# A change to a kernel

A Trainium2 kernel in raw Bass. Each change is traced through the code before it is run; then its result is given, and at the end why.

## The inputs

From the reference program:

~~~python
D_MODEL = 1024
BATCH = 1
SEQ = 256
DEPTH = 4
N_MIXERS = 3
N_A = (DEPTH + 2) // 3
N_B = (DEPTH + 1) // 3
N_C = DEPTH // 3
BLOCK = 128
N_META = 16
PAD = BLOCK - N_META
NEG = -1e30
DEEPNORM_ALPHA = (2.0 * DEPTH) ** 0.25
DEEPNORM_BETA = (8.0 * DEPTH) ** -0.25
LN_EPS = 1e-5
RMS_EPS = 1e-6
FOX_HEADS = 16
FOX_HEAD_DIM = 64
FOX_GATE_BIAS = 4.0
SWA_Q_HEADS = 16
SWA_KV_HEADS = 2
SWA_HEAD_DIM = 64
WINDOW = 128
ROPE_THETA = 500000.0
ROPE_DIM = SWA_HEAD_DIM // 4
MLA_HEADS = 16
MLA_Q_LORA = 384
MLA_KV_LORA = 256
MLA_NOPE = 64
MLA_ROPE = 32
MLA_V = 64
MLA_ROPE_THETA = 10000.0
D_FF = 2816
CONV_W = 3
kernel_name = "hybrid_fox_swa_mla_convffn_trunk"
~~~

The reference program's inputs, by name, type and shape:

~~~text
x: float32 [1, 256, 1024]
meta_tokens: float32 [16, 1024]
ln1_g: float32 [4, 1024]
ln1_b: float32 [4, 1024]
ln2_g: float32 [4, 1024]
ln2_b: float32 [4, 1024]
fox_w_in: float32 [2, 1024, 3088]
fox_b_f: float32 [2, 16]
fox_w_o: float32 [2, 1024, 1024]
swa_w_in: float32 [1, 1024, 1280]
swa_sinks: float32 [1, 16]
swa_w_o: float32 [1, 1024, 1024]
mla_w_a: float32 [1, 1024, 672]
mla_g_q: float32 [1, 384]
mla_g_kv: float32 [1, 256]
mla_w_uq: float32 [1, 384, 1536]
mla_w_ukv: float32 [1, 256, 2048]
mla_w_o: float32 [1, 1024, 1024]
ffn_w_in: float32 [4, 1024, 5632]
ffn_conv_w: float32 [4, 3, 5632]
ffn_conv_b: float32 [4, 5632]
ffn_w_out: float32 [4, 2816, 1024]
~~~

## The kernel

This version passes the check below. Parts that the changes do not touch are left out, as marked.

~~~python
from contextlib import ExitStack
import numpy as np
import concourse.bass as bass
from concourse import mybir
F32 = mybir.dt.float32
F32R = mybir.dt.float32r
ALU = mybir.AluOpType
ACT = mybir.ActivationFunctionType
P = 128
D = 1024
DC = D // P
SEQ = 256
N_META = 16
T = SEQ + N_META
# ... lines 15 to 19 left out
HEADS = 16
HD = 64
ROPE_DIM = HD // 4
WINDOW = 128
Q_LORA, KV_LORA, MLA_ROPE = 384, 256, 32
D_FF = 2816
FC = D_FF // P
FA = 13
SPLIT = (FA + 1) // 2
LAT = 8
UNIT = 8 * P
RING = 4
CENTER_DVE = 5
AHEAD = RING - 1
BANKS = 4
O_LEAD, O_LED = 2, 6
# ... lines 36 to 41 stand in the diff
PCOL = (0, P, 3 * P)
PW = PCOL[2] + T
TAIL = T - 2 * P
PT1, PT2, PTW = T, T + P + TAIL, T + P + 2 * TAIL
KINDS = tuple(("fox", "swa", "mla")[i % 3] for i in range(DEPTH))
K_ROWS = {"fox": HD + 1, "swa": HD, "mla": HD + MLA_ROPE}
SCALE = {"fox": HD ** -0.5, "swa": HD ** -0.5, "mla": (HD + MLA_ROPE) ** -0.5}
class Stage:
    def __init__(self, name, panels, units, body=None, banks=BANKS, shift=0):
# ... lines 51 to 74 stand in the diff
    return Stage(name, [[(3 * j + u, t, k) for u, t, k in one] for j in range(DC)], 3 * DC, 4)
# ... lines 76 to 82 stand in the diff
    u = p = 0
    layers = []
    for kind in KINDS:
        stages = {}
        for s in MIXER[kind] + FFN:
            stages[s.name] = (s, u, p)
            u += s.units
            p += len(s.panels)
        layers.append(stages)
    return layers, u, p
LAYERS, N_UNITS, _ = plan()
NEXT = [s for a, kind in enumerate(KINDS) for s in
# ... lines 95 to 110 left out
CONST, N_CONST = const_columns()
INITS = 8
def build_program(nc, x, weights, consts, out):
    with ExitStack() as ctx:
        def sb(name, shape, dt=F32):
            return ctx.enter_context(nc.sbuf_tensor(name, shape, dt))
        def sem(name):
            return ctx.enter_context(nc.semaphore(name))
        h_all = sb("h", [P, DC + 2, T])
        h, squares = h_all[:, 0:DC], h_all[:, DC:DC + 2]
        h_hi = sb("h_hi", [P, DC, ROW], F32R)[:, :, 0:T]
        h_lo = sb("h_lo", [P, DC, ROW], F32R)[:, :, 0:T]
        hid_hi = sb("hid_hi", [P, FA, ROW], F32R)[:, :, 0:T]
        hid_lo = sb("hid_lo", [P, FA, ROW], F32R)[:, :, 0:T]
        with nc.sbuf_tensor("keys", [P, HEADS, T], F32) as keys:
            pass
        hid2 = sb("hid2", [P, 2, FC - FA, ROW], F32R)[:, :, :, 0:T]
        queries = sb("queries", [P, HEADS, T])
        q_rope = sb("q_rope", [P, 4, T])
        v_tok = sb("v_tok", [P, 3, D])
        raw = [sb(f"raw{s}", [P, UNIT]) for s in range(RING)]
        w_hi = [sb(f"w_hi{s}", [P, UNIT], F32R) for s in range(RING)]
        w_lo = [sb(f"w_lo{s}", [P, UNIT], F32R) for s in range(RING)]
# ... lines 134 to 137 left out
        probs = sb("probs", [P, 4, PW])
        probs_t = sb("probs_t", [P, 2, PTW])
        stats = sb("stats", [P, 2, 2, 3])
        neg_sinks = sb("neg_sinks", [P, HEADS])
        sink_exp = sb("sink_exp", [P, 2, 3])
        rinv = sb("rinv", [P, 2, 3])
        y = sb("y", [P, 4, T])
        gated = sb("gated", [P, T])
# ... lines 146 to 151 stand in the diff
            return cst[0:rows, a:b]
        mean_sq, mean = y[:, 2, :], y[:, 3, :]
        ident, ones = c("ident"), c("ones")
        ln_par = c("ln").rearrange("p (n two k) -> p n two k", two=2, k=DC)
        conv_par = c("conv").rearrange("p (l j w) -> p l j w", l=DEPTH, w=4)
        gate_w = c("gate_w").rearrange("p (n k m) -> p n k m", n=2, k=DC)
        x_view = x.rearrange("k p t -> p k t")
        raw_landed = [sem(f"raw_landed{s}") for s in range(RING)]
        x_landed = [sem(f"x_landed{n}") for n in range(X_PARTS)]
        const_landed, out_stored = sem("const_landed"), sem("out_stored")
        hi_ready, lo_ready, w_used = sem("hi_ready"), sem("lo_ready"), sem("w_used")
        panel_done, bank_free = sem("panel_done"), sem("bank_free")
        init_done = sem("init_done")
        mean_done, mean_squared, mean_copied = sem("mean_done"), sem("mean_squared"), sem("mean_copied")
        sq_mean_done, var_done, std_done = sem("sq_mean_done"), sem("var_done"), sem("std_done")
        sums_added, centered = sem("sums_added"), sem("centered")
        squared, rescaled, norm_hi = sem("squared"), sem("rescaled"), sem("norm_hi")
        affine_done, h_ready, out_ready = sem("affine_done"), sem("h_ready"), sem("out_ready")
        taken, scored, masked = sem("taken"), sem("scored"), sem("masked")
        exped, normed, transposed = sem("exped"), sem("normed"), sem("transposed")
        pt_copied, mixed = sem("pt_copied"), sem("mixed")
        o_hi, o_split = sem("o_hi"), sem("o_split")
        v_turned, v_copied = sem("v_turned"), sem("v_copied")
# ... lines 175 to 182 stand in the diff
        class Own:
            def __init__(self, eng, s):
                self.eng, self.s, self.base, self.k = eng, s, 0, 0
                self.i, self.per, self.looping = 0, 0, False
            def turn(self, i, per, first=0):
                if not self.looping:
                    self.base += self.k
                self.i, self.per, self.k, self.looping = i, per, 0, True
# ... lines 191 to 195 left out
            def link(self, ins):
                ins.then_inc(self.s, 1)
                self.k += 1
                value = self.i * self.per + (self.off + self.k) if self.looping else self.base + self.k
                self.eng.wait_ge(self.s, value)
        def bank(p, n=BANKS):
            return ps[:, p % n, 0:T]
# ... lines 203 to 205 left out
        def v_t(m):
            return q_rope[:, m % 4, :]
# ... lines 208 to 212 left out
        def turns(eng, n, emit, first=0):
# ... lines 214 to 220 left out
        def _(sp):
# ... lines 222 to 228 left out
            def unit(u, s):
                sp.wait_ge(lo_ready, u - (RING - 1))
                src = weights[u] if isinstance(u, int) else weights[bass.ds(u, 1)].rearrange("a p n -> p (a n)")
# ... lines 232 to 243 left out
        def _(pe):
# ... lines 245 to 286 left out
            def gemm(layer, name, rhs, ready=None, after=None, lead=0, straight=False, led=0):
                s, u0, p0 = LAYERS[layer][name]
                t0 = LAST_FROM.get(name, 0) if layer == DEPTH - 1 else 0
                def turn(i):
                    for j in range(s.body):
                        if isinstance(i, int) and i == 0 and j < lead:
                            if j == 0:
                                leading_panels(s, u0, p0, rhs, ready, lead, t0, range(led, DC))
                        else:
                            panel(s, u0, p0, i, j, rhs, ready, t0)
                        if after is not None:
                            after(i, j)
                if straight:
                    for i in range(s.turns):
                        turn(i)
                elif lead:
                    turn(0)
                    turns(pe, s.turns, turn, first=1)
                else:
                    turns(pe, s.turns, turn)
# ... lines 307 to 310 left out
            def from_latent(first):
                return lambda k: (hid_hi[:, LAT + first + k, :], hid_lo[:, LAT + first + k, :])
# ... lines 313 to 317 left out
            def turn_value(m, where):
                b = ps[:, where]
                for ch in (2, 0, 1):
                    a, e = ch * P, min(T, (ch + 1) * P)
                    t = pe.transpose(b[0:e - a, ch * P:(ch + 1) * P], v_t(m)[:, a:e], ident)
                t.then_inc(v_turned, 1)
# ... lines 324 to 365 left out
            def mix(a, kind, m):
                pe.wait_ge(pt_copied, HEADS * a + 2 * m + 2)
                pe.wait_ge(o_split, PAIRS * a + m)
                for n, (t, lo, c0) in enumerate(((0, 0, 0), (1, P, PT1), (2, 2 * P, PT2))):
                    for s in range(2):
                        hn = 2 * m + s
                        col = (hn // 8 if kind == "swa" else hn) * HD
                        ins = pe.matmul(ps[HD * s:HD * s + HD, 6, lo:T], v_tok[:, t, col:col + HD],
                                        probs_t[:, s, c0:c0 + T - lo], start=n == 0, stop=n == 2)
                ins.then_inc(mixed, 1)
# ... lines 376 to 400 left out
            def lead_o(a, kind, ks):
                s, u0, p0 = LAYERS[a]["o"]
                t0 = LAST_FROM["o"] if a == DEPTH - 1 else 0
                leading_panels(s, u0, p0, from_first, lambda k: o_ready(a, kind, k), O_LEAD, t0, ks)
            n_swap = [0]
            n_fox = 0
            for a, kind in enumerate(KINDS):
# ... lines 408 to 462 left out
                elif kind == "swa":
                    perm = c("perm_swa")
                    gemm(a, "vk", from_h, nr, lead=2)
                    sq, uq, pq = LAYERS[a]["q"]
                    pv = LAYERS[a]["vk"][2]
                    first_swap = n_swap[0]
                    def swap(src, done, where=7):
                        pe.wait_ge(bank_free, done)
                        if n_swap[0] >= first_swap + 2:
                            pe.wait_ge(roped, n_swap[0])
                        pe.matmul(ps[:, where, 0:T], perm, src, start=True, stop=True).then_inc(swapped, 1)
                        n_swap[0] += 1
                    base = n_swap[0] + 1
                    for m in range(PAIRS + 2):
                        if m >= 2:
                            pe.wait_ge(roped, base + m - 1)
                            score_pair(a, kind, m - 2)
                        if m == 3:
                            pe.wait_ge(v_copied, n_v[0] + 1)
# ... lines 482 to 490 left out
                        if m == 0:
                            swap(q_rope[:, 0, :], pv + 2, 6)
                            turn_value(1, 4)
                        if m >= 3:
                            mix(a, kind, m - 3)
                        if m >= PAIRS:
                            lead_o(a, kind, (range(3, 4), range(5, O_LED))[m - PAIRS])
                    n_v[0] += 1
# ... lines 499 to 581 stand in the diff
                output(2 * a, "o", from_first, lambda k: o_ready(a, kind, k), after_o, O_LEAD, O_LED)
                gemm(a, "up", from_h, norm_ready(2 * a + 1), lead=3)
                output(2 * a + 1, "down", from_hidden, lambda k: pe.wait_ge(hid_ready, FC * a + k + 1))
        @block.scalar
        def _(act):
            own = Own(act, act_own)
            def split_hi(u):
                u, slot, rounds = u
                act.wait_ge(raw_landed[slot], rounds * 16)
                if not (isinstance(u, int) and u < RING):
                    act.wait_ge(w_used, u - (RING - 1))
                act.activation(w_hi[slot][:], raw[slot][:], ACT.Copy).then_inc(hi_ready, 1)
            def units_of(layer, name, i, j):
                s, u0, _ = LAYERS[layer][name]
                for u in s.new_units(j):
                    first = u0 + u + AHEAD
# ... lines 598 to 602 left out
            def gemm(layer, name, evac=None, links=0, straight=False):
                s, _, p0 = LAYERS[layer][name]
                def turn(i):
                    own.turn(i, links)
                    for j in range(s.body):
                        for u in units_of(layer, name, i, j):
                            split_hi(u)
                        if evac is not None:
                            evac(i, j, i * s.body + (p0 + j))
                if straight:
                    for i in range(s.turns):
                        turn(i)
                else:
                    turns(act, s.turns, turn)
                own.turned(s.turns)
            n_v = [0]
            def copy_value(m, where):
                act.wait_ge(v_turned, n_v[0] + m + 1)
                b = ps[:, where]
                act.activation(v_tok[0:16, 2, m * P:(m + 1) * P], b[0:16, 2 * P:3 * P], ACT.Copy)
                act.activation(v_tok[:, 0:2, m * P:(m + 1) * P],
                               b[:, 0:2 * P].rearrange("p (c n) -> p c n", c=2), ACT.Copy).then_inc(v_copied, 1)
            def exps(a, kind, hn):
# ... lines 626 to 629 left out
                if kind == "swa":
                    a0, _ = CONST["sinks"]
# ... lines 632 to 639 left out
            def copy_turned(a, hn):
                s = hn % 2
                act.wait_ge(transposed, HEADS * a + hn + 1)
                if hn >= 2:
                    act.wait_ge(mixed, PAIRS * a + hn // 2)
                act.activation(probs_t[:, s, 0:PT2], ps[:, 4 + s, 0:PT2], ACT.Copy)
                act.activation(probs_t[0:TAIL, s, PT2:PTW], ps[0:TAIL, 4 + s, PT2:PTW],
                               ACT.Copy).then_inc(pt_copied, 1)
# ... lines 648 to 650 left out
            def split_panel(a, name, j):
                for u in units_of(a, name, 0, j):
                    split_hi(u)
# ... lines 654 to 696 left out
            for a, kind in enumerate(KINDS):
# ... lines 698 to 721 left out
                    def take_q(m):
                        act.wait_ge(panel_done, pq + 2 * m + 1)
                        act.activation(queries[:, m, :], bank(pq + 2 * m, 2), ACT.Copy,
                                       scale=SCALE["fox"]).then_inc(taken, 1)
# ... lines 726 to 750 left out
                elif kind == "swa":
# ... lines 752 to 771 left out
                    n_v[0] += 1
                else:
                    pa = LAYERS[a]["a"][2]
                    g0 = CONST["rms_g"][0]
                    def open_latent(k):
                        act.wait_ge(panel_done, pa + k + 1)
                        if k >= 4:
                            act.wait_ge(lat_sum, k - 3)
# ... lines 780 to 818 stand in the diff
                out_hi(a, PAIRS - 1)
                output(2 * a, "o")
                pu = LAYERS[a]["up"][2]
                def silu(k, slot):
                    act.wait_ge(bank_free, k * 2 + (pu + 1 - 2 * FC * a))
                    act.activation(y[:, 2 * slot, :], y[:, 2 * slot, :], ACT.Silu).then_inc(silu_done, 1)
                def hidden_hi(k, dst):
                    act.wait_ge(gate_mul, k + 1)
                    act.activation(dst, gated[:], ACT.Copy).then_inc(hid_hi_done, 1)
                def up_turn(least):
                    def turn(i):
                        for j in range(4):
# ... lines 831 to 844 left out
                            act.wait_ge(panel_done, i * 4 + (pu + j + 1))
                            act.activation(y[:, j, :], bank(pu + j), ACT.Identity,
                                           scale=col(2), bias=col(3)).then_inc(conv_begun, 1)
# ... lines 848 to 855 left out
        def _(pool):
            own = Own(pool, pool_own)
            pool.memset(dec[:].bitcast(F32), 0.0).then_inc(init_done, 1)
            pool.memset(eps[:, 0:1], LN_EPS).then_inc(init_done, 1)
            pool.memset(eps[:, 1:2], RMS_EPS).then_inc(init_done, 1)
# ... lines 861 to 903 left out
        def _(dve):
            own = Own(dve, dve_own)
            copy = dve.tensor_copy
            def tt(out_, a_, b_, op):
                return dve.tensor_tensor(out_, a_, b_, op)
            def split_lo(u, slot):
                dve.wait_ge(hi_ready, u + 1)
                tt(w_lo[slot][:], raw[slot][:], w_hi[slot][:].bitcast(F32), ALU.subtract).then_inc(lo_ready, 1)
            def split_units(layer, name, i, j):
                s, u0, _ = LAYERS[layer][name]
                for u in s.new_units(j):
                    first = u0 + u + AHEAD
                    if isinstance(i, int) and i * s.body_units + first >= N_UNITS:
                        continue
                    split_lo(i * s.body_units + first, first % RING)
            def gemm(layer, name, evac, links=0, before=None, straight=False, late=None):
                s, u0, p0 = LAYERS[layer][name]
                def turn(i):
                    if links is not None:
                        own.turn(i, links)
                    for j in range(s.body):
# ... lines 925 to 935 left out
                        dve.wait_ge(panel_done, i * s.body + (p0 + j + 1))
# ... lines 937 to 946 left out
            def rope(qn, swap_no, cos, sin, dst, rows=P, where=7):
                tt(y[0:rows, 0, :], qn[0:rows], cos[0:rows], ALU.mult)
                dve.wait_ge(swapped, swap_no)
                own.link(tt(y[0:rows, 1, :], ps[0:rows, where, 0:T], sin[0:rows], ALU.mult))
                return tt(dst, y[0:rows, 0, :], y[0:rows, 1, :], ALU.add)
            def mask_scores(a, kind, hn):
                h0, s = HEADS * a, hn % 2
                mask = c("mask_window" if kind == "swa" else "mask_causal")
                dve.wait_ge(scored, h0 + hn + 1)
                for ch, (lo, hi) in enumerate(CHUNKS):
# ... lines 957 to 963 stand in the diff
            def normalise(a, kind, hn):
                h0, s = HEADS * a, hn % 2
                dve.wait_ge(exped, h0 + hn + 1)
                total = stats[:, s, 1, :]
                if kind == "swa":
                    own.link(tt(rinv[:, s, :], total, sink_exp[:, s, :], ALU.add))
                    total = rinv[:, s, :]
                own.link(dve.reciprocal(rinv[:, s, :], total))
                for ch, (lo, hi) in enumerate(CHUNKS):
                    pr = probs[0:hi - lo, hn % 4, PCOL[ch]:PCOL[ch] + hi]
                    ins = dve.tensor_scalar(pr, pr, rinv[0:hi - lo, s, ch:ch + 1], None, ALU.mult)
                ins.then_inc(normed, 1)
            def out_lo(a, m):
                dve.wait_ge(o_hi, PAIRS * a + m + 1)
                tt(hid_lo[:, m, :], ps[:, 6, 0:T], hid_hi[:, m, :].bitcast(F32), ALU.subtract).then_inc(o_split, 1)
            def output(n, stage):
# ... lines 980 to 989 left out
                def before(i, j):
# ... lines 991 to 997 left out
                def join(i, j, b, pn):
                    k = i * 4 + j
                    dve.scalar_tensor_tensor(h[:, k, :], h[:, k, :], ALPHA, b,
                                             ALU.mult, ALU.add).then_inc(bank_free, 1)
# ... lines 1002 to 1007 left out
                for k in range(CENTER_DVE):
                    ins = tt(h[:, k, :], h[:, k, :], ps[:, 5, 0:T], ALU.subtract)
# ... lines 1010 to 1031 left out
            for a, kind in enumerate(KINDS):
# ... lines 1033 to 1072 left out
                    def take_k(m):
                        dve.wait_ge(panel_done, pq + 2 * m + 2)
                        b = bank(pq + 2 * m + 1, 2)
                        copy(keys[:, m, :], b).then_inc(bank_free, 2)
# ... lines 1077 to 1089 left out
                elif kind == "swa":
                    cos, sin = c("cos_swa"), c("sin_swa")
                    pq = LAYERS[a]["q"][2]
                    def vk_evac(i, j, b, pn):
                        copy(v_t(1) if j == 0 else q_rope[:, 0, :], b).then_inc(bank_free, 1)
                    pv = LAYERS[a]["vk"][2]
                    split_units(a, "vk", 0, 0)
                    for j in range(2):
                        dve.wait_ge(panel_done, pv + j + 1)
                        vk_evac(0, j, bank(pv + j), pv + j)
                    split_units(a, "vk", 0, 1)
                    dve.wait_ge(bank_free, pv + 2)
                    n_swap += 1
                    n_v += 1
                    base = n_swap
                    def rope_keys():
                        own.link(rope(q_rope[:, 0, :], base, cos, sin, q_rope[:, 0, :], where=6))
                        for g in range(2):
                            for r in range(2):
                                ins = copy(keys[64 * r:64 * r + 64, g, :], q_rope[64 * g:64 * g + 64, 0, :])
                        ins.then_inc(roped, 1)
                    def rope_q(m):
                        dve.wait_ge(roped, base + m)
                        qn = queries[:, m, :]
                        rope(qn, base + m + 1, cos, sin, qn).then_inc(roped, 1)
                    for m in range(PAIRS + 2):
# ... lines 1116 to 1125 left out
                        if m < PAIRS:
                            split_units(a, "q", 0, m)
                            dve.wait_ge(panel_done, pq + m + 1)
                            dve.tensor_scalar(queries[:, m, :], bank(pq + m, 2), SCALE["swa"], None,
                                              ALU.mult).then_inc(bank_free, 1)
                            dve.wait_ge(bank_free, pq + m + 1)
                        if m == 0:
                            rope_keys()
                    n_swap += 8
# ... lines 1135 to 1147 stand in the diff
                            return
                        dve.wait_ge(lat_hi, j + 1)
# ... lines 1150 to 1157 stand in the diff
                        dve.wait_ge(swapped, base)
                        tt(scores[0:32, 1, 0:T], ps[0:32, 7, 0:T], sin[0:32], ALU.mult).then_inc(roped, 1)
# ... lines 1160 to 1170 stand in the diff
                        own.link(tt(y[:, 1, :], ps[:, 7, 0:T], sin, ALU.mult))
                        for t in range(4):
# ... lines 1173 to 1226 stand in the diff
                def conv(i, j, b, pn):
                    idx = i * 4 + j
                    par = conv_par[:, a]
                    col = (lambda w: par[:, idx, w:w + 1]) if isinstance(idx, int) else \
                        (lambda w: par[:, bass.ds(idx, 1), w])
                    yj = y[:, j, :]
                    dve.wait_ge(conv_begun, i * 4 + (2 * FC * a + j + 1))
                    own.link(dve.scalar_tensor_tensor(yj[:, 1:T], b[:, 0:T - 1], col(1), yj[:, 1:T],
                                                      ALU.mult, ALU.add))
                    dve.scalar_tensor_tensor(yj[:, 2:T], b[:, 0:T - 2], col(0), yj[:, 2:T],
                                             ALU.mult, ALU.add).then_inc(bank_free, 1)
                gemm(a, "up", conv, links=4)
                output(2 * a + 1, "down")
def panels(w):
    k, n = w.shape
    return w.reshape(k // P, P, n // P, P).transpose(2, 1, 0, 3)
def units(w, per_unit=1):
    a = panels(w)
    n, _, kt, _ = a.shape
    a = a.reshape(n // per_unit, per_unit, P, kt, P).transpose(0, 2, 1, 3, 4).reshape(n // per_unit, P, -1)
    full = np.zeros((a.shape[0], P, UNIT), a.dtype)
    full[:, :, :a.shape[2]] = a
    return full
# ... lines 1250 to 1257 left out
def layer_units(a, kind, inp):
    j = a // 3
    if kind == "fox":
        w = inp["fox_w_in"][j]
        qk = np.stack([units(w[:, :D]), units(w[:, D:2 * D])], 1).reshape(2 * DC, P, UNIT)
        mixer = [units(w[:, 2 * D:3 * D]), qk, units(inp["fox_w_o"][j])]
    elif kind == "swa":
        w = inp["swa_w_in"][j]
        kd = 2 * HD
        mixer = [units(m) for m in (w[:, D + kd:], w[:, D:D + kd], w[:, :D], inp["swa_w_o"][j])]
    else:
        wa = inp["mla_w_a"][j]
        wide = np.zeros((D, 6 * P), wa.dtype)
# ... lines 1271 to 1282 stand in the diff
def rope_tables(dim, theta, period):
    inv = (np.float32(theta) ** (-np.arange(0, dim, 2, dtype=np.float32) / np.float32(dim))).astype(np.float32)
    ang = np.arange(T, dtype=np.float32)[:, None] * inv[None, :]
    cos, sin = np.ones((P, T), np.float32), np.zeros((P, T), np.float32)
    perm = np.zeros((P, P), np.float32)
    half = dim // 2
    for p in range(P):
# ... lines 1290 to 1299 left out
        for ch, (lo, hi) in enumerate(CHUNKS):
# ... lines 1301 to 1305 left out
def const_block(inp):
    block = np.zeros((P, N_CONST), np.float32)
    def put(name, a, rows=P):
        lo, hi = CONST[name]
# ... lines 1310 to 1337 left out
    inp = {k: np.asarray(v) for k, v in inputs.items()}
# ... lines 1339 to 1352 left out
~~~

## The check

Each version is built for the chip and then run in the instruction-level simulator with its race detector on. The run must end, and the outputs must be finite and agree with the reference within bounds. A version can fail by a data race, a semaphore race, a deadlock, NaN or inf, wrong values, a read of memory that it has not written, or a refusal by the build. The simulator fills memory that was never written with NaN and refuses most reads of bytes that still belong to an earlier tile. The race detector takes semaphore waits and drains, with what follows from them, as order. Queue order serves between TensorE's matmuls and transposes, except in the row-tile case below; on another engine it does not order a compute instruction's write after an earlier compute instruction's read, whatever the distance. It also counts as data races, when nothing orders them, two engines on one PSUM bank and 32-partition quadrant, reads included; two matmuls from different row tiles of one tiling mode into one bank and quadrant; and two Pool instructions in which different Q7 cores both read or both write the same 16 partitions, the cores being counted from each operand's start partition. A wait on an engine's compute instruction covers its earlier compute instructions. Most reads of SBUF or PSUM bytes last written under another tensor's name are refused, padding included.

## Change 1, to the kernel above

~~~diff
--- before.py
+++ after.py
@@ -36,6 +36,7 @@
 X_PARTS = 2
 ROW = 288
 PAIRS = HEADS // 2
+ROPED0 = 1 + PAIRS + 1
 CHUNKS = ((0, N_META), (N_META, N_META + P), (N_META + P, T))
 SCOL = (0, 16, 160, 432)
 SW = SCOL[3]
@@ -51,24 +52,21 @@
         self.name, self.panels, self.units, self.banks, self.shift = name, panels, units, banks, shift
         self.body = body or len(panels)
         self.turns = len(panels) // self.body
-        self.body_units = units // self.turns
+        self.body_units = units // max(1, self.turns)
     def new_units(self, j):
         before = {u for p in self.panels[:j] for u, _, _ in p}
         return sorted({u for u, _, _ in self.panels[j]} - before)
 def whole(name, n, body=None, banks=BANKS, shift=0):
     return Stage(name, [[(j, k, k) for k in range(DC)] for j in range(n)], n, body, banks, shift)
-PAIR_TILES = (Q_LORA // P, KV_LORA // P, KV_LORA // P)
-ROPE_AFTER = 2
-RK = Q_LORA // P
+QT, KT = Q_LORA // P, KV_LORA // P
+ROPE_PANELS = 4
+def rope_head(name):
+    return Stage(name, [[(0, r * QT + k, k) for k in range(QT)] for r in range(2)], 1, banks=2)
 def latent_pairs(name):
-    one = [[(sum(PAIR_TILES[:w]) + k, k) for k in range(PAIR_TILES[w])] for w in range(3)]
-    rope = [[(r * RK + k, k) for k in range(RK)] for r in range(2)]
-    groups = [rope] + [one] * ROPE_AFTER + [rope] + [one] * (PAIRS - ROPE_AFTER)
-    return Stage(name, [[(u, t, k) for t, k in p] for u, g in enumerate(groups) for p in g], PAIRS + 2, banks=2)
-def pair_panel_at(m):
-    return 3 * m + (2 if m < ROPE_AFTER else 4)
-def rope_panel_at(r):
-    return r if r < 2 else 3 * ROPE_AFTER + r
+    sizes = [QT] * (ROPE_PANELS - 2) + [QT, KT] * PAIRS
+    first = [sum(sizes[:j]) for j in range(len(sizes))]
+    panels = [[((f + k) // DC, (f + k) % DC, k) for k in range(n)] for f, n in zip(first, sizes)]
+    return Stage(name, panels, -(-sum(sizes) // DC), banks=2)
 DOWN_TILES = (8, 7, 7)
 def down(name):
     one = [(u, t, sum(DOWN_TILES[:u]) + t) for u in range(3) for t in range(DOWN_TILES[u])]
@@ -76,7 +74,7 @@
 MIXER = {
     "fox": [whole("v", 8, 4), whole("qk", 16, banks=2), whole("o", 8, 4)],
     "swa": [whole("vk", 2), whole("q", 8, banks=2), whole("o", 8, 4, shift=2)],
-    "mla": [whole("a", 6), latent_pairs("qkv"), whole("o", 8, 4)],
+    "mla": [whole("a", 6), rope_head("r"), Stage("vt", [], 2, body=1), latent_pairs("qk"), whole("o", 8, 4)],
 }
 FFN = [whole("up", 2 * FC, 4), down("down")]
 def plan():
@@ -146,6 +144,8 @@
         totals = sb("totals", [P, 2, T])
         rstd = sb("rstd", [P, T])
         eps = sb("eps", [P, 4])
+        lat_col = sb("lat_col", [P, 2, 3])
+        q_scale = sb("q_scale", [P, 3])
         ps = ctx.enter_context(nc.psum_tensor("ps", [P, 8, 512], F32))
         def c(name, rows=P):
             a, b = CONST[name]
@@ -175,8 +175,9 @@
         gate_done, gate_act, decay_done = sem("gate_done"), sem("gate_act"), sem("decay_done")
         swapped, roped, rope_key = sem("swapped"), sem("roped"), sem("rope_key")
         key_roped = sem("key_roped")
-        lat_sq, lat_sum, lat_std, lat_hi = (
-            sem(n) for n in ("lat_sq", "lat_sum", "lat_std", "lat_hi"))
+        lat_sq, lat_sum, lat_std, lat_hi, lat_scale = (
+            sem(n) for n in ("lat_sq", "lat_sum", "lat_std", "lat_hi", "lat_scale"))
+        vt_done, vt_copied, q_taken = (sem(n) for n in ("vt_done", "vt_copied", "q_taken"))
         conv_begun, silu_done, gate_mul, hid_hi_done, hid_ready = (
             sem(n) for n in ("conv_begun", "silu_done", "gate_mul", "hid_hi_done", "hid_ready"))
         dve_own, act_own, pool_own = sem("dve_own"), sem("act_own"), sem("pool_own")
@@ -499,83 +500,94 @@
                 else:
                     perm = c("perm_mla")
                     pa = LAYERS[a]["a"][2]
-                    sq, uq, pq = LAYERS[a]["qkv"]
+                    sr, ur, pr = LAYERS[a]["r"]
+                    _, uv, _ = LAYERS[a]["vt"]
+                    sq, uq, pq = LAYERS[a]["qk"]
                     def sum_squares(ks):
+                        is_q = ks[0] == 0
                         for k in ks:
                             pe.wait_ge(lat_sq, k + 1)
-                            pe.matmul(ps[:, 5 if k < 3 else 6, 0:T], ones, y[:, k % 4, :],
-                                      start=k in (0, 3), stop=k in (2, 4)).then_inc(lat_sum, 1)
-                    def swap(src, done):
-                        pe.wait_ge(bank_free, done)
+                            if not is_q:
+                                pe.matmul(ps[:, 6, 0:T], ones, y[:, k % 4, :], start=k == ks[0], stop=k == ks[-1])
+                        cols = ((0, P), (N_META, N_META + P), (N_META + P, T)) if is_q else \
+                            ((0, P), (P, 2 * P), (2 * P, T))
+                        for n, (lo, hi) in enumerate(cols):
+                            for k in ks:
+                                ins = pe.matmul(ps[0:hi - lo, 5 if is_q else 4, n:n + 1], y[:, k % 4, lo:hi],
+                                                ones[:, 0:1], start=k == ks[0], stop=k == ks[-1])
+                        ins.then_inc(lat_sum, len(ks))
+                    def swap(src):
                         pe.wait_ge(roped, n_swap[0])
                         pe.matmul(ps[:, 7, 0:T], perm, src, start=True, stop=True).then_inc(swapped, 1)
                         n_swap[0] += 1
                     def after_a(i, j):
                         if j == 3:
-                            sum_squares(range(3))
+                            sum_squares(range(QT))
                         if j == 5:
-                            sum_squares((3, 4))
-                    def latent_panel(j, first):
-                        panel(sq, uq, pq, 0, j, from_latent(first), None, 0)
+                            sum_squares(range(QT, QT + KT))
                     def swap_rope(r):
-                        if r >= 2:
-                            pe.wait_ge(v_copied, n_v[0] + r - 1)
-                        swap(y[:, 2 + r % 2, :], pq + rope_panel_at(r) + 1)
+                        pe.wait_ge(bank_free, pr + r + 1)
+                        swap(y[:, 2 + r % 2, :])
+                    def value_panel(n):
+                        chunk, half = n // 2, n % 2
+                        lo, hi = chunk * P, min(T, (chunk + 1) * P)
+                        if n >= 2:
+                            pe.wait_ge(vt_copied, n - 1)
+                        out_ = ps[0:hi - lo, 2 + n % 2]
+                        for k in range(KT):
+                            slot = (uv + k) % RING
+                            if n == 0:
+                                pe.wait_ge(lo_ready, uv + k + 1)
+                            whi, wlo = (w[slot][:, half * 512:half * 512 + 512] for w in (w_hi, w_lo))
+                            xhi, xlo = (x[:, LAT + QT + k, lo:hi] for x in (hid_hi, hid_lo))
+                            m = pe.matmul(out_, xhi, whi, start=k == 0, stop=False)
+                            if n == 0 and k == 0:
+                                m.then_inc(w_used, 1)
+                            pe.matmul(out_, xlo, whi, start=False, stop=False)
+                            m = pe.matmul(out_, xhi, wlo, start=False, stop=k == KT - 1)
+                            if n == 5 and k == 0:
+                                m.then_inc(w_used, 1)
+                        m.then_inc(vt_done, 1)
                     base = n_swap[0]
                     gemm(a, "a", from_h, nr, after=after_a, lead=3)
-                    pe.wait_ge(bank_free, pa + 3)
-                    latent_panel(0, 0)
-                    swap(gated[:], pa + 6)
-                    latent_panel(1, 0)
-                    pe.wait_ge(bank_free, pa + 5)
+                    pe.wait_ge(bank_free, pa + 4)
+                    panel(sr, ur, pr, 0, 0, from_latent(0), None, 0)
+                    panel(sr, ur, pr, 0, 1, from_latent(0), None, 0)
+                    pe.wait_ge(bank_free, pa + 6)
+                    swap(gated[:])
+                    for n in range(6):
+                        value_panel(n)
+                        if n in (1, 3):
+                            swap_rope(n // 2)
+                    for r in range(2):
+                        panel(sq, uq, pq, 0, r, from_latent(0), None, 0)
                     for m in range(PAIRS + 1):
-                        p = pair_panel_at(m)
-                        if m == 0:
-                            latent_panel(p, 0)
-                            swap_rope(0)
-                        elif m < PAIRS:
-                            latent_panel(p, 0)
+                        p = pq + 2 + 2 * m
+                        if m >= 3:
+                            mix(a, kind, m - 3)
                         if m == 1:
-                            pe.wait_ge(roped, base + 2)
                             pe.wait_ge(rope_key, 1)
+                            pe.wait_ge(vt_copied, 6)
+                            swap_rope(2)
                         if m == 3:
-                            pe.wait_ge(roped, base + 3)
-                        if m == 5:
-                            pe.wait_ge(roped, base + 4)
-                        if m == 7:
-                            pe.wait_ge(roped, base + 5)
+                            swap_rope(3)
                         if m:
-                            pe.wait_ge(bank_free, pq + pair_panel_at(m - 1) + 2)
+                            pe.wait_ge(roped, base + 2 + (m - 1) // 2)
+                            pe.wait_ge(q_taken, m)
+                            pe.wait_ge(bank_free, p)
                             score(a, kind, 2 * m - 2)
                             score(a, kind, 2 * m - 1)
+                        if m < PAIRS:
+                            panel(sq, uq, pq, 0, 2 + 2 * m, from_latent(0), None, 0)
                         if m >= 2:
                             turn(a, 2 * m - 4)
                             turn(a, 2 * m - 3)
                         if m < PAIRS:
-                            latent_panel(p + 1, 3)
-                            latent_panel(p + 2, 3)
-                        if m == 0:
-                            swap_rope(1)
-                        if m == ROPE_AFTER - 1:
-                            latent_panel(rope_panel_at(2), 0)
-                            latent_panel(rope_panel_at(3), 0)
-                        if m == ROPE_AFTER:
-                            swap_rope(2)
-                        if m == ROPE_AFTER + 1:
-                            swap_rope(3)
-                        if m:
-                            pe.wait_ge(bank_free, pq + pair_panel_at(m - 1) + 3)
-                            pe.wait_ge(roped, n_swap[0])
-                            if m >= 2:
-                                pe.wait_ge(v_copied, n_v[0] + m - 1)
-                            turn_value(m - 1, 7)
+                            panel(sq, uq, pq, 0, 3 + 2 * m, from_latent(QT), None, 0)
                         if m == PAIRS:
                             lead_o(a, kind, range(0, 5))
-                        if m >= 2:
                             mix(a, kind, m - 2)
-                    n_v[0] += 8
-                    pe.wait_ge(v_copied, n_v[0])
-                    lead_o(a, kind, range(5, O_LED))
+                            lead_o(a, kind, range(5, O_LED))
                 def after_o(i, j):
                     if i * 4 + j == O_LEAD - 1:
                         pe.wait_ge(masked, HEADS * (a + 1))
@@ -780,39 +792,77 @@
                         act.activation(y[:, k % 4, :], bank(pa + k), ACT.Square).then_inc(lat_sq, 1)
                         act.activation(hid_hi[:, LAT + k, :], bank(pa + k), ACT.Identity,
                                        scale=cst[:, g0 + k:g0 + k + 1]).then_inc(lat_hi, 1)
-                    def latent_root(n):
-                        act.wait_ge(lat_sum, (3, 5)[n])
+                    def latent_root(dst, src, n):
                         over = (SCALE["mla"] ** -2, 1.0)[n]
-                        act.activation(squares[:, n, :], ps[:, 5 + n, 0:T], ACT.Sqrt,
-                                       scale=float(D) / (Q_LORA, KV_LORA)[n] * over,
-                                       bias=eps[:, (3, 1)[n]:(4, 2)[n]]).then_inc(lat_std, 1)
+                        rows = dst.shape[0]
+                        return act.activation(dst, src, ACT.Sqrt, scale=float(D) / (Q_LORA, KV_LORA)[n] * over,
+                                              bias=eps[0:rows, (3, 1)[n]:(4, 2)[n]])
                     def after_a(i, j, pn):
                         if j < 5:
                             open_latent(j)
                         if j < 4:
                             affine(2 * a - 1, (2 * j, 2 * j + 1))
-                        if j == 4:
-                            latent_root(0)
                     gemm(a, "a", after_a)
-                    split_panel(a, "qkv", 0)
-                    latent_root(1)
+                    act.wait_ge(lat_sum, QT + KT)
+                    latent_root(lat_col[:, 1, 0:2], ps[:, 4, 0:2], 1)
+                    latent_root(lat_col[0:N_META, 1, 2:3], ps[0:N_META, 4, 2:3], 1)
+                    latent_root(lat_col[:, 0, :], ps[:, 5, 0:3], 0).then_inc(lat_std, 1)
+                    latent_root(squares[:, 1, :], ps[:, 6, 0:T], 1).then_inc(lat_std, 1)
+                    def split_unit(u):
+                        split_hi((u, u % RING, u // RING + 1))
+                    sr, ur, pr = LAYERS[a]["r"]
+                    _, uv, _ = LAYERS[a]["vt"]
+                    sq, _, pq = LAYERS[a]["qk"]
+                    def take_r(r):
+                        p = pr + r
+                        act.wait_ge(panel_done, p + 1)
+                        act.wait_ge(bank_free, p)
+                        if r >= 2:
+                            act.wait_ge(roped, ROPED0 + r - 1)
+                        act.activation(y[:, 2 + r % 2, :], bank(p, 2), ACT.Copy).then_inc(bank_free, 1)
+                    def copy_vt(n):
+                        chunk, half = n // 2, n % 2
+                        rows = min(T, (chunk + 1) * P) - chunk * P
+                        act.wait_ge(vt_done, n + 1)
+                        if n == 0:
+                            act.wait_ge(lat_scale, 1)
+                        act.activation(v_tok[0:rows, chunk, half * 512:half * 512 + 512], ps[0:rows, 2 + n % 2],
+                                       ACT.Copy, scale=lat_col[0:rows, 1, chunk:chunk + 1]).then_inc(vt_copied, 1)
+                    def take_q(m):
+                        p = pq + 2 + 2 * m
+                        act.wait_ge(panel_done, p + 1)
+                        for s in range(2):
+                            ins = act.activation(queries[0:HD, 2 * m + s, :], bank(p, 2)[HD * s:HD * s + HD], ACT.Copy)
+                        ins.then_inc(q_taken, 1)
+                    for r in range(2):
+                        take_r(r)
+                    split_unit(ur + AHEAD)
+                    for n in range(6):
+                        copy_vt(n)
+                        if n == 0:
+                            split_unit(uv + AHEAD)
+                    split_unit(uv + 1 + AHEAD)
+                    for r in range(2):
+                        split_panel(a, "qk", r)
+                        take_r(2 + r)
                     for m in range(PAIRS + 1):
                         if m >= 3:
                             out_hi(a, m - 3)
-                        if m < PAIRS:
-                            split_panel(a, "qkv", pair_panel_at(m))
                         if m:
                             exps(a, kind, 2 * m - 2)
-                        if m >= 2:
+                        if m < PAIRS:
+                            take_q(m)
+                            split_panel(a, "qk", 2 + 2 * m)
+                        if m == PAIRS:
                             copy_turned(a, 2 * m - 4)
                             copy_turned(a, 2 * m - 3)
                         if m:
                             exps(a, kind, 2 * m - 1)
-                        if m == ROPE_AFTER - 1:
-                            split_panel(a, "qkv", rope_panel_at(2))
-                        if m:
-                            copy_value(m - 1, 7)
-                    n_v[0] += 8
+                        if m < PAIRS:
+                            split_panel(a, "qk", 3 + 2 * m)
+                        if 2 <= m < PAIRS:
+                            copy_turned(a, 2 * m - 4)
+                            copy_turned(a, 2 * m - 3)
                 out_hi(a, PAIRS - 2)
                 copy_turned(a, HEADS - 2)
                 copy_turned(a, HEADS - 1)
@@ -957,7 +1007,7 @@
                     r, cols = hi - lo, slice(SCOL[ch], SCOL[ch + 1])
                     ins = dve.tensor_tensor_reduce(
                         out=scores[0:r, s, cols], in0=ps[0:r, 2 + s, cols],
-                        in1=mask[0:r, cols], scale=-1.0,
+                        in1=mask[0:r, cols], scale=q_scale[0:r, ch:ch + 1] if kind == "mla" else -1.0,
                         scalar=neg_sinks[0:r, hn:hn + 1] if kind == "swa" else 3.0e38, op0=ALU.add, op1=ALU.min,
                         accum_out=stats[0:r, s, 0, ch:ch + 1])
                 ins.then_inc(masked, 1)
@@ -1135,13 +1185,10 @@
                 else:
                     cos, sin = c("cos_mla"), c("sin_mla")
                     g0 = CONST["rms_g"][0]
-                    sq, _, pq = LAYERS[a]["qkv"]
-                    def latent_rstd(n):
-                        dve.wait_ge(lat_std, n + 1)
-                        own.link(dve.reciprocal(squares[:, n, :], squares[:, n, :]))
-                    def before_a(i, j):
-                        if j == 5:
-                            latent_rstd(0)
+                    sr, ur, pr = LAYERS[a]["r"]
+                    _, uv, _ = LAYERS[a]["vt"]
+                    sq, _, pq = LAYERS[a]["qk"]
+                    kv_rstd = squares[:, 1, :]
                     def close_latent(i, j, b, pn):
                         if j == 5:
                             copy(gated[:], b).then_inc(bank_free, 1)
@@ -1150,8 +1197,14 @@
                         dve.scalar_tensor_tensor(hid_lo[:, LAT + j, :], b, cst[:, g0 + j:g0 + j + 1],
                                                  hid_hi[:, LAT + j, :].bitcast(F32), ALU.mult,
                                                  ALU.subtract).then_inc(bank_free, 1)
-                    q_rstd, kv_rstd = squares[:, 0, :], squares[:, 1, :]
-                    gemm(a, "a", close_latent, links=None, before=before_a, straight=True)
+                    def split_unit(u):
+                        split_lo(u, u % RING)
+                    def scales():
+                        dve.wait_ge(lat_std, 1)
+                        dve.reciprocal(lat_col[0:N_META, 1, 2:3], lat_col[0:N_META, 1, 2:3])
+                        dve.reciprocal(lat_col[:, 1, 0:2], lat_col[:, 1, 0:2]).then_inc(lat_scale, 1)
+                        own.link(dve.reciprocal(q_scale[:], lat_col[:, 0, :]))
+                        own.link(dve.tensor_scalar(q_scale[:], q_scale[:], -1.0, None, ALU.mult))
                     def rope_key_rows():
                         dve.wait_ge(bank_free, LAYERS[a]["a"][2] + 6)
                         own.link(tt(scores[0:32, 0, 0:T], gated[0:32, :], cos[0:32], ALU.mult))
@@ -1160,11 +1213,9 @@
                         dve.wait_ge(roped, base)
                         tt(scores[0:32, 0, 0:T], scores[0:32, 0, 0:T], scores[0:32, 1, 0:T],
                            ALU.add).then_inc(key_roped, 1)
-                    def take_r(m):
-                        dve.wait_ge(panel_done, pq + rope_panel_at(m) + 1)
-                        tt(y[:, 2 + m % 2, :], bank(pq + rope_panel_at(m), 2), q_rstd, ALU.mult).then_inc(bank_free, 1)
                     def rope_r(m):
-                        dve.wait_ge(bank_free, pq + rope_panel_at(m) + 1)
+                        dve.wait_ge(bank_free, pr + m + 1)
+                        dve.wait_ge(lat_sum, QT + KT)
                         dve.wait_ge(roped, base + m)
                         tt(y[:, 0, :], y[:, 2 + m % 2, :], cos, ALU.mult)
                         dve.wait_ge(swapped, base + m + 1)
@@ -1173,54 +1224,43 @@
                             r = slice(32 * t, 32 * t + 32)
                             ins = tt(queries[64:96, 4 * m + t, :], y[r, 0, :], y[r, 1, :], ALU.add)
                         ins.then_inc(roped, 1)
+                    def take_k(m):
+                        p = pq + 3 + 2 * m
+                        dve.wait_ge(panel_done, p + 1)
+                        b = bank(p, 2)
+                        tt(keys[0:64, 2 * m, :], b[0:64], kv_rstd[0:64], ALU.mult)
+                        tt(keys[0:64, 2 * m + 1, :], b[64:128], kv_rstd[64:128], ALU.mult).then_inc(bank_free, 2)
+                    gemm(a, "a", close_latent, links=None, straight=True)
                     n_swap += 1
                     base = n_swap
-                    split_units(a, "qkv", 0, 0)
-                    take_r(0)
+                    assert base == ROPED0
+                    scales()
                     rope_key_rows()
-                    latent_rstd(1)
-                    take_r(1)
-                    def take(m, which):
-                        j = pair_panel_at(m) + which
-                        dve.wait_ge(panel_done, pq + j + 1)
-                        b = bank(pq + j, 2)
-                        if which == 2:
-                            if m >= 4:
-                                dve.wait_ge(v_turned, n_v + m - 3)
-                            tt(v_t(m), b, kv_rstd, ALU.mult).then_inc(bank_free, 1)
-                            return
-                        dst, by = ((queries, q_rstd), (keys, kv_rstd))[which]
-                        tt(dst[0:64, 2 * m, :], b[0:64], by[0:64], ALU.mult)
-                        tt(dst[0:64, 2 * m + 1, :], b[64:128], by[64:128], ALU.mult).then_inc(bank_free, 1)
+                    split_unit(ur + AHEAD)
+                    rope_r(0)
+                    split_unit(uv + AHEAD)
+                    dve.wait_ge(lat_std, 2)
+                    own.link(dve.reciprocal(kv_rstd, kv_rstd))
+                    rope_r(1)
+                    split_unit(uv + 1 + AHEAD)
+                    for r in range(2):
+                        split_units(a, "qk", 0, r)
                     for m in range(PAIRS + 1):
                         if m >= 3:
                             out_lo(a, m - 3)
-                        if m < PAIRS:
-                            take(m, 0)
-                        if m == 0:
-                            rope_r(0)
                         if m:
                             mask_scores(a, kind, 2 * m - 2)
                             mask_scores(a, kind, 2 * m - 1)
                         if m < PAIRS:
-                            take(m, 1)
-                            split_units(a, "qkv", 0, pair_panel_at(m))
-                            take(m, 2)
-                        if m == 0:
-                            rope_r(1)
-                        if m == ROPE_AFTER - 1:
-                            take_r(2)
-                            split_units(a, "qkv", 0, rope_panel_at(2))
-                            take_r(3)
+                            split_units(a, "qk", 0, 2 + 2 * m)
+                            take_k(m)
+                            split_units(a, "qk", 0, 3 + 2 * m)
                         if m:
                             normalise(a, kind, 2 * m - 2)
                             normalise(a, kind, 2 * m - 1)
-                        if m == ROPE_AFTER:
-                            rope_r(2)
-                        if m == ROPE_AFTER + 1:
-                            rope_r(3)
+                        if m in (2, 4):
+                            rope_r(1 + m // 2)
                     n_swap += 4
-                    n_v += 8
                 out_lo(a, PAIRS - 2)
                 out_lo(a, PAIRS - 1)
                 output(2 * a, "o")
@@ -1271,12 +1311,16 @@
         wide[:, :wa.shape[1]] = wa
         uq = inp["mla_w_uq"][j].reshape(Q_LORA, HEADS, HD + MLA_ROPE)
         ukv = inp["mla_w_ukv"][j].reshape(KV_LORA, HEADS, 2 * HD)
-        tiles = np.concatenate([panels(uq[:, :, :HD].reshape(Q_LORA, D)), panels(ukv[:, :, :HD].reshape(KV_LORA, D)),
-                                panels(ukv[:, :, HD:].reshape(KV_LORA, D))], 2)
-        pairs = np.zeros((PAIRS, P, UNIT), wa.dtype)
-        pairs[:, :, :sum(PAIR_TILES) * P] = tiles.reshape(PAIRS, P, -1)
-        rope = units(uq[:, :, HD:].reshape(Q_LORA, HEADS * MLA_ROPE), 2)
-        mixer = [units(wide), rope[:1], pairs[:ROPE_AFTER], rope[1:], pairs[ROPE_AFTER:], units(inp["mla_w_o"][j])]
+        rope = panels(uq[:, :, HD:].reshape(Q_LORA, HEADS * MLA_ROPE))
+        queries, keys = panels(uq[:, :, :HD].reshape(Q_LORA, D)), panels(ukv[:, :, :HD].reshape(KV_LORA, D))
+        tiles = [rope[r][:, k] for r in range(2, ROPE_PANELS) for k in range(QT)]
+        for m in range(PAIRS):
+            tiles += [queries[m][:, k] for k in range(QT)] + [keys[m][:, k] for k in range(KT)]
+        tiles += [np.zeros((P, P), wa.dtype)] * (-len(tiles) % DC)
+        qk = np.stack(tiles).reshape(-1, DC, P, P).transpose(0, 2, 1, 3).reshape(-1, P, UNIT)
+        values = np.ascontiguousarray(ukv[:, :, HD:].reshape(KT, P, D))
+        mixer = [units(wide), units(uq[:, :, HD:].reshape(Q_LORA, HEADS * MLA_ROPE), 2)[:1], values, qk,
+                 units(inp["mla_w_o"][j])]
     up = units(inp["ffn_w_in"][a])
     up = np.stack([up[:FC], up[FC:]], 1).reshape(2 * FC, P, UNIT)
     return mixer + [up, down_units(inp["ffn_w_out"][a])]
~~~

### Trace

1. Hunks in order.
- ROPED0 = 10 is added, and `body_units` gains a guard for zero turns.
- Stage "qkv" becomes "r" (2 panels, 1 unit), "vt" (0 panels, 2 units) and "qk" (18 panels, 6 units).
- `lat_col` and `q_scale` are new (24 + 12 bytes a partition). Semaphores `lat_scale`, `vt_done`, `vt_copied`, `q_taken` are new.
- PE: squares are also summed into columns of banks 4 and 5; value panels go to banks 2 and 3; scores, mixes and swaps are reordered.
- ACT: roots into `lat_col` and `squares[:,1]`; `take_r`, `copy_vt`, `take_q`.
- DVE: `q_scale` enters the mask instruction; `scales`, `take_k`, new rope positions; `v_turned` use leaves MLA.
- Host: tiles packed eight to a unit.

2. Packing. Sizes are 3,3 then (3,2) eight times: 46 tiles, so 6 units with 2 zero tiles. The host list follows the same order: rope 2, rope 3, then queries and keys of each m. The transpose to (unit, P, DC, P) puts tile t at columns 128t. "r" takes `[:1]` of two-per-unit rope panels, tile r*3+k, as the Stage says. The values are (2,128,1024), exactly UNIT. Layout agrees.

3. Unit ring. Stage "a" looks ahead to ur, uv, uv+1. The explicit splits give ur+3 = uq, uv+3 = uq+1, uv+4 = uq+2, and the qk panels give uq+3 onward. No unit is missed or doubled. ACT waits `w_used >= u-3`: for uq that is ur, for uq+1 it is uv (the increment at n=0, k=0, when unit ur is finished), for uq+2 it is uv+1 (n=5, k=0, on the last matmul that reads slot uv). This fits a count raised when the next unit begins. The body of `panel` is left out, as are the SP loop and NEXT, so how they treat a zero-panel stage or a straddling panel is not visible.

4. Panel numbers, taking down as 8 panels: pa = 84+70 = 154, pr = 160, pq = 162, o at 180. "a" uses banks 2,3,0,1,2,3. Panels pr, pr+1 use banks 0 and 1, whose readers are pa+2 and pa+3; `pe.wait_ge(bank_free, pa + 4)` covers both and hid_lo 0 to 2. Value panels use banks 2 and 3, last read for pa+4 and pa+5; `bank_free, pa + 6` closes that.

5. Does `lat_sum` still order y? Square 4 overwrites y[:,0] after `lat_sum >= 1`. The first increment is now 3, on the last column matmul of the q group, and matmuls complete in program order. PE waits there only for lat_sq 3, which ACT supplies before square 4. There is no cycle. The column groups in bank 5 run one after another, each started with `start`; the Trainium skill on PSUM says that clears bits, not data, so finished columns survive. All rows of columns 0 to 2 in bank 5 and 0 to 1 in bank 4 are written; column 2 of bank 4 has 16 rows, and ACT reads `[0:N_META]` of it.

6. Are unwritten bytes read? `lat_col[:,0,:]` is whole; `lat_col[16:,1,2]` is never written, and `copy_vt` uses rows = 16 for chunk 2. `q_scale` is written whole. Its columns follow CHUNKS: rows 0..15 of column 0 are tokens 0..15, then 16..143 and 144..271. `lat_scale` is attached to the second reciprocal and covers the first.

7. Values. q_scale = -SCALE/rms per query token. Nope and rope query parts are both raw now, so one factor per score row is right. A masked -1e30 times at most about a thousand stays finite. Keys still get kv_rstd, values get it by token; the shared rope key is unscaled as before. The scale operand is now [rows,1] fp32 at partition 0 beside an immediate; the Trainium skill on VectorE allows a [P,1] scalar operand. Whether the builder accepts it in `scale=` is not shown.

8. `bank_free` now has increments from two engines. `take_r(0)` waits for bank_free 160, all of DVE's; r=1 waits for 161. DVE next increments in `take_k(0)`, after panel_done 166. Could that overtake `take_r(3)`? Panel 165 reuses bank 1 of panel 163, so its own bank wait, in left-out lines, should be 164. PE's printed waits agree: at m=1, bank_free 166. ACT's take_q raises `q_taken` instead, and PE waits `q_taken, m` before rewriting bank 0.

9. Rope counters. SWA leaves 9. swap(gated) needs roped 9 and makes swapped 10; DVE base = 10, and the assert holds. `rope_r(0)`: swapped 11, roped 11. `take_r(2)` rewrites y[:,2] after roped 11, `take_r(3)` rewrites y[:,3] after 12. `swap_rope(2)` at m=1 needs roped 12, given before DVE's loop. `swap_rope(3)` at m=3 needs 13, from DVE at m=2, whose work needs only PE m=2. Scores wait 11 at m=1,2; 12 at 3,4; 13 at 5,6; 14 at 7,8, matching heads 4r to 4r+3.

10. Prologue deadlock? swap_rope(0) follows value panel 1, which needs no copy. Value panel 2 needs vt_copied 1, hence lat_scale, which DVE gives first. swap_rope(1) after n=3 needs roped 11. DVE then splits uq+1 after ACT's copy 0. ACT's copies 4 and 5 need PE past swap_rope(1), whose precursors lie earlier. It drains.

11. Main loop. PE m=3: mix(0) needs pt_copied for heads 0,1, from ACT m=2. copy_turned(2) at ACT m=3 needs mixed 1, given at the head of PE m=3. ACT's split for panel 3+2m waits for PE's turns, which need normalise from DVE's previous trip. m=8: mix(5), scores, turns 12 and 13, lead_o 0..4 (out_lo up to 4), mix(6) needing pt_copied 14 and o_split 6. ACT copies 12 and 13 before exps(15), and DVE's out_lo(5) heads its trip. lead_o's pair 5 is ready then. The leading o panels use banks 0 and 1, freed by bank_free 180 and q_taken 8.

12. Removed waits. The turned values took `v_copied` with them; mix now rests on `vt_copied, 6` at m=1, which also clears banks 2 and 3 before the first score. n_v drops its 8 on all three engines alike. Pool's read of `scores` rows precedes the first score by `rope_key`.

13. Same-engine hazards: rope_r(1) rewrites y[:,0] after `roped, base+1`, which covers its reading adds; q_scale's two steps are linked; kv_rstd is linked before take_k.

14. No fault was found in printed lines. The riskiest new access is take_q's read of bank 0 against the next query panel, closed by `pe.wait_ge(q_taken, m)`. Left-out `panel`, NEXT and SP code and the `scale=` operand keep some doubt. The forecast is a pass.

Verdict before the run: it passes the check (chance of passing: 75 in 100).

### Result

The version passed the check. It also gave the right result on a Trainium2 chip.

## Why change 1 passed

A near version failed with a semaphore race:

~~~text
SemaphoreRace: Activation (I-9244) increments semaphore 112:bank_free from 160 to 161 and is not ordered after PE (I-3993)'s wait for it >= 160, which can be met by DVE (I-12708) (incremented it to 160) and also by this update: on hardware the wait may pass after either.
~~~

From that version to this one:

~~~diff
--- before.py
+++ after.py
@@ -817,6 +817,7 @@
                         p = pr + r
                         act.wait_ge(panel_done, p + 1)
+                        act.wait_ge(bank_free, p)
                         if r >= 2:
-                            act.wait_ge(roped, ROPED0 + r)
+                            act.wait_ge(roped, ROPED0 + r - 1)
                         act.activation(y[:, 2 + r % 2, :], bank(p, 2), ACT.Copy).then_inc(bank_free, 1)
                     def copy_vt(n):
~~~

The tightest place is `bank_free`, which now counts increments from two engines. With pa = 84 + 70 = 154, PE waits `pe.wait_ge(bank_free, pa + 6)`, that is 160, before `swap(gated[:])` and the value panels. The 160th increment must be DVE's `copy(gated[:], b)`.

Panel pr is issued earlier, ahead of that wait, so `take_r(0)` can have its panel while DVE still owes its 160th increment. `act.wait_ge(bank_free, p)`, with p = 160, holds ACT until DVE's 160 are in. ACT's first increment is then always 160 to 161, after PE's condition is already true.

The near version lacked that line. The message names ACT's 160 to 161 update, PE's wait for 160 and DVE's increment: without the wait, ACT's increment could supply the count in place of DVE's copy. The deciding rule comes from the message: no different increment may be able to meet the wait.

The other changed line waits for `ROPED0 + r - 1` in place of `ROPED0 + r`. `rope_r(0)` raises `roped` to 11 and `rope_r(1)` to 12, exactly what rewriting y[:,2] and y[:,3] needs. The near version's 13 at r = 3 comes only from `rope_r(2)`, inside DVE's main loop, behind ACT's own later work: likely a hang, which the message does not report.

The trace in hindsight. The forecast was right. Step 8 decided it: `take_r(0)` waits for bank_free 160, "all of DVE's". It did not pair this with PE's wait for 160, though step 4 quoted that wait as closing banks 2 and 3; the last step named `take_q` as the riskiest access instead. Step 9's roped values 11 and 12 recount correctly.

Steps 3, 8 and 12 leaned on left-out lines: the `panel` body, its bank wait, and Pool's reads. The pass settles, for this kernel, the `scale=` operand and the handling of the zero-panel stage and straddling panels.

To carry over. When a change moves some increments of a counting semaphore to a second engine, check for every wait on it whether the new engine could supply the count before the first engine's increment, and look for a wait on the earlier total ahead of the new increment.
